# A change to a kernel

A Trainium2 kernel in raw Bass. Each change is traced through the code before it is run; then its result is given, and at the end why.

## The inputs

From the reference program:

~~~python
D_MODEL = 1024
BATCH = 1
SEQ = 256
DEPTH = 2
HEAD_DIM = 64
ROT_DIM = HEAD_DIM // 4
ROPE_THETA = 500000.0
NORM_EPS = 1e-6
NEG_INF = -1e30
MOBA_HEADS = 8
MOBA_BLOCK = 256
MOBA_TOPK = 3
MOBA_Q_CHUNK = 32
NSA_HEADS = 8
NSA_KV_HEADS = 2
NSA_GROUP = NSA_HEADS // NSA_KV_HEADS
NSA_CMP_LEN = 32
NSA_CMP_STRIDE = 16
NSA_CMP_HIDDEN = 256
NSA_SEL_BLOCK = 64
NSA_SEL_TOPK = 16
NSA_WINDOW = 512
NSA_Q_CHUNK = 32
NSA_FORCE = 1e4
DIFF_HEADS = 8
DIFF_QK_DIM = HEAD_DIM
DIFF_V_DIM = 2 * HEAD_DIM
DIFF_Q_CHUNK = 128
FFN_HIDDEN = -(-8 * D_MODEL // (3 * 256)) * 256
MOBA_W = MOBA_HEADS * HEAD_DIM
NSA_Q_W = NSA_HEADS * HEAD_DIM
NSA_KV_W = 3 * 2 * NSA_KV_HEADS * HEAD_DIM
NSA_GATE_W = 3 * NSA_HEADS
SPARSE_IN = 3 * MOBA_W + NSA_Q_W + NSA_KV_W + NSA_GATE_W
SPARSE_SPLITS = [MOBA_W, 2 * MOBA_W, 3 * MOBA_W, 3 * MOBA_W + NSA_Q_W, 3 * MOBA_W + NSA_Q_W + NSA_KV_W]
SPARSE_OUT = MOBA_W + NSA_Q_W
DIFF_OUT = DIFF_HEADS * DIFF_V_DIM
GRID_W = 64
CTX_LEN = 256
def setup_inputs(seed=0):
    out = dict(first_inputs(seed))
    for name, value in second_inputs(seed + 1).items():
        if name != "x":
            out[name + "_2"] = value
    return out
def setup_inputs(seed=0):
    import zlib
    import numpy as np
    out = dict(_drawn_inputs(seed))
    spreads = {}
    factors = {'attn_norm': 4.057,
     'moba_q_norm': 8.0,
     'moba_k_norm': 8.0,
     'nsa_q_norm': 8.0,
     'nsa_k_norm': 8.0,
     'nsa_cmp_pos': 7.296,
     'diff_q_norm': 8.0,
     'diff_k_norm': 8.0,
     'diff_out_norm': 5.885,
     'ctx_2': 4.216,
     'norm_g_2': 4.592,
     'pool_scale_2': 8.0,
     'attn_q_g_2': 28.529,
     'attn_k_g_2': 27.093,
     'final_g_2': 8.243}
    for name, (base, spread) in spreads.items():
        noise = np.random.default_rng([zlib.crc32(name.encode()), seed]).standard_normal(out[name].shape)
        drawn = base * np.exp(spread * noise) if base else spread * noise
        out[name] = __import__('jax').numpy.asarray(drawn.astype(out[name].dtype))
    for name, factor in factors.items():
        out[name] = (out[name] * factor).astype(out[name].dtype)
    return out
~~~

## The kernel

This version passes the check below. Parts that the changes do not touch are left out, as marked.

~~~python
from contextlib import ExitStack
import numpy as np
import concourse.bass as bass
from concourse import mybir
F32 = mybir.dt.float32
F32R = mybir.dt.float32r
BF16 = mybir.dt.bfloat16
I32 = mybir.dt.int32
ALU = mybir.AluOpType
ACT = mybir.ActivationFunctionType
AX = mybir.AxisListType.X
P = 128
D = 1024
S = 256
TT = S // P
KT = D // P
# ... lines 17 to 28 left out
SPLIT_SLOTS = 3
# ... lines 30 to 81 left out
def build(nc, x, c, positions, ada_w, ada_b, attn_norm, ffn_norm, ffn_w_gate, ffn_w_up, ffn_w_down,
# ... lines 83 to 88 left out
    with stack:
        def sb(name, shape, dt=F32):
            return stack.enter_context(nc.sbuf_tensor(name, shape, dt))
        sems = {}
        def sem(name):
            if name not in sems:
                sems[name] = stack.enter_context(nc.semaphore(name))
            return sems[name]
        res = sb("res", [P, 2, TT, D])
        hT_hi = sb("hT_hi", [P, KT, S], F32R)
        hT_lo = sb("hT_lo", [P, KT, S], F32R)
# ... lines 100 to 103 left out
        whi = sb("whi", [P, SPLIT_SLOTS, 2048], F32R)
        wlo = sb("wlo", [P, SPLIT_SLOTS, 2048], F32R)
        modrow = sb("modrow", [P, MOD_SLOTS, 256])
        gate_b = sb("gate_b", [P, D])
# ... lines 108 to 131 left out
        zero16 = sb("zero16", [1, 512], BF16)
        hbuf = sb("hbuf", [P, 2, 512])
# ... lines 134 to 142 left out
        ps = stack.enter_context(nc.psum_tensor("ps", [P, 8, 512], F32))
# ... lines 144 to 146 left out
        def wk(a, n):
            return work[:, a:a + n]
        ident = const("ident")
        D_BANKS = (4, 5, 6, 2)
        ADA_BANK = 7
        H_BANKS = (2, 0, 1, 3)
        T_BANKS = (6, 0, 1, 3)
        xn = wk(12288, 2048).rearrange("p (t n) -> p t n", t=TT)
        full = wk(14336, 2048).rearrange("p (k n) -> p k n", k=KT)
        hid = wk(0, 8192)
# ... lines 157 to 164 left out
        KC, KS, KW, VC, MV, VS, VW, NG = 1536, 1664, 1792, 1920, 2048, 2560, 2688, 2816
        r1 = wk(0, TT * 3072).rearrange("p (t n) -> p t n", t=TT)
        qt1 = wk(6144, 4096).rearrange("p (r n) -> p r n", r=16)
        kvc = wk(0, 2048).rearrange("p (t n) -> p t n", t=TT)
        kvl = wk(2048, 2048).rearrange("p (t n) -> p t n", t=TT)
        q3 = wk(4096, 2048).rearrange("p (t n) -> p t n", t=TT)
# ... lines 171 to 175 left out
        def seg(name, kind, srcs, count, width=1024):
            base = segs[-1]["base"] + segs[-1]["count"] if segs else 0
            segs.append(dict(name=name, kind=kind, srcs=srcs, count=count, base=base, width=width))
            return segs[-1]
# ... lines 180 to 186 left out
        for n in range(3):
            seg(f"in1_{n}", "row", [DFI[:, :, n * 1024:(n + 1) * 1024]], 4)
# ... lines 189 to 196 stand in the diff
        seg("q3", "row", [QKV[:, :, 0:1024]], 4)
        seg("kvl", "row", [QKV[:, :, 1024:2048]], 4)
# ... lines 199 to 201 left out
        by_name = {s_["name"]: s_ for s_ in segs}
# ... lines 203 to 206 left out
        def unit_parts(s_, i, dst):
# ... lines 208 to 220 left out
            if kind == "pair":
                at = (i // 2) * 256
                return [(dst, s_["srcs"][i % 2][:, :, at:at + 256])]
            at = i * 256
# ... lines 225 to 232 left out
        tile0_done, quarter_done = sem("tile0_done"), sem("quarter_done")
        raw_full = [sem(f"raw_full{j}") for j in range(RAW_SLOTS + 10)]
        hi_ready, lo_ready, unit_done = sem("hi_ready"), sem("lo_ready"), sem("unit_done")
        act_hi_ready, act_lo_ready = sem("act_hi_ready"), sem("act_lo_ready")
        def lo_wait(eng, u, half):
            eng.wait_ge(lo_ready, 2 * u + 1 + half)
        def down_index(u):
            return sum(max(0, min(s_["count"], u - s_["base"])) for s_ in segs if s_["kind"] == "down")
        def end_of(name):
            return by_name[name]["base"] + by_name[name]["count"] - 1
        hid_base, n_ = {}, 2
        for s_ in segs:
# ... lines 245 to 248 left out
        hid_done, hact_done = sem("hid_done"), sem("hact_done")
# ... lines 250 to 263 left out
        def units(n):
            for _ in range(n):
                ORDER.append(("w", counted["w"]))
                counted["w"] += 1
        def extras(n):
            for _ in range(n):
                ORDER.append(("a", counted["a"]))
                counted["a"] += 1
        def up_to(name, n=0):
            units(by_name[name]["base"] + n - counted["w"])
# ... lines 274 to 279 left out
        for _ in range(4):
# ... lines 281 to 288 left out
        for _ in range(4):
# ... lines 290 to 296 left out
        extras(4)
        up_to("up1", 3)
# ... lines 299 to 309 stand in the diff
        extras(4)
        up_to("out3", 2)
# ... lines 312 to 339 left out
        act_emptied, dve_emptied = sem("act_emptied"), sem("dve_emptied")
        act_count, dve_count = [0], [0]
        for kind_ in PANEL_KIND:
# ... lines 343 to 363 stand in the diff
                         qt1[:, 2 * g:2 * g + 2, :]) for g in range(8)]
            q = [([q3[:, t, r * P:(r + 1) * P] for r in (2 * g, 2 * g + 1) for t in range(TT)],
# ... lines 366 to 368 left out
        def sparse_source(r, t):
            if r < 8:
                return [r0[:, t, r * P:(r + 1) * P]]
            if 12 <= r < 14:
                at = (KS, KW)[r - 12]
# ... lines 374 to 376 left out
        SPARSE_TURNS = [(0, 0, "act"), (2, 1, "dve"), (4, 3, "act"), (6, 0, "dve"),
# ... lines 378 to 431 left out
        block = stack.enter_context(nc.Block())
# ... lines 433 to 492 left out
                    sp.wait_ge(sem("hT_ready"), len(HT_STEPS))
# ... lines 494 to 508 left out
        def _(act):
# ... lines 510 to 515 left out
            def link(ins):
                chained[0] += 1
                ins.then_inc(chain, 1)
                act.wait_ge(chain, chained[0])
# ... lines 520 to 524 left out
            def split_to(last):
                while split_next[0] <= min(last, UNITS - 1):
                    u = split_next[0]
                    split_next[0] += 1
                    raw_wait(act, "w", u)
                    if u >= SPLIT_SLOTS:
                        act.wait_ge(unit_done, u - SPLIT_SLOTS + 1)
                    for h in range(2):
                        split_half(u, h)
            def split_hidden(s_, i):
                u = s_["base"] + i
                d = down_index(u)
                act.wait_ge(hid_done, hid_base[s_["name"][4:]] + i + 1)
                if i >= 2:
                    act.wait_ge(unit_done, u - 1)
                nc.scalar.activation(act_hi[:, d % 2, :], hid[:, 512 * i:512 * i + 512], ACT.Copy).then_inc(act_hi_ready, 1)
            def hidden_out(s_, i):
                u = s_["base"] + i
                tag = s_["name"][2:]
                if s_["kind"] == "pair":
                    if i % 2:
                        return
# ... lines 547 to 562 stand in the diff
                last = end_of(name)
                for i in range(s_["count"]):
# ... lines 565 to 571 left out
                    split_to(min(u + 3, last + 1) if hold_last else u + 3)
                    if s_["kind"] != "down" and i < s_["count"] - 2:
# ... lines 574 to 579 stand in the diff
                act.wait_ge(dve_emptied, dve_count[panel + 1])
                for v, q in zip(views, squares_of(views, sq)):
# ... lines 582 to 594 left out
            def sparse_turn(g):
                r, bank, _ = SPARSE_TURNS[g]
                act.wait_ge(sem("turned0"), g + 1)
                nc.scalar.activation(qt0[:, r:r + 2, :].rearrange("p a b -> p (a b)"), ps[:, bank, :], ACT.Copy).then_inc(sem("turn_act0"), 1)
            def panel_rows(rows, col, width):
                act.wait_ge(tile0_done, ROW_PANELS.index(panel_no[0]) + 1)
                for h in range(2):
                    w = min(512, width - 512 * h)
                    nc.scalar.activation(rows[:, 0, col + 512 * h:col + 512 * h + w], ps[:, D_BANKS[h], 0:w], ACT.Copy).then_inc(act_emptied, 1)
            def next_panel():
                panel_no[0] += 1
            def norm_rows():
                n = norm_no[0]
                norm_no[0] += 1
# ... lines 609 to 620 stand in the diff
                def rooted(t):
                    act.wait_ge(sem("half_sum"), 2 * n + t + 1)
# ... lines 623 to 630 left out
                if n < len(NORMS):
                    act.wait_ge(sem("rstd0"), n + 1)
# ... lines 633 to 642 stand in the diff
                    elif b == 1 or n == 0 and b == 2:
# ... lines 644 to 650 stand in the diff
                    if n == 0 and b == 1:
                        split_to(1)
            def norm(held):
                norm_rows()
                norm_columns()
                split_to(held)
            def gate():
                e = gate_no[0]
                gate_no[0] += 1
                if e > 0:
                    act.wait_ge(dve_emptied, dve_count[res_panels[e - 1] + 1])
                for h in range(2):
                    act.wait_ge(gate_psum, 2 * e + h + 1)
                    nc.scalar.activation(gate_b[:, 512 * h:512 * h + 512], ps[:, gate_bank(e, h), :], ACT.Copy).then_inc(gate_copied, 1)
# ... lines 665 to 805 left out
            attention(1)
            out_turn(1)
# ... lines 808 to 824 stand in the diff
            next_panel()
            norm(end_of("kvc") + 3)
# ... lines 827 to 846 left out
        def _(pool):
            def bias(g):
# ... lines 849 to 854 left out
                for strm in range(2 if g >= 12 else 1):
                    pool.dma_start(modrow[strm:P:32, g % MOD_SLOTS, :], row).then_inc(bias_landed[g % MOD_SLOTS], 16)
            def bias_after(g):
                old = g - MOD_SLOTS
                if old % 3 == 2:
                    last = max(e for e, (l, strm, f) in enumerate(GATES) if (l, f) == (old // 6, old % 6 // 3))
                    pool.wait_ge(gate_psum, 2 * last + 2)
# ... lines 862 to 879 stand in the diff
            chain = sem("dve_chain")
            vector_no = [0]
            halved = [0]
            panel_no = [0]
            split_next = [0]
            norm_no = [0]
            gate_no = [0]
# ... lines 887 to 890 left out
            def need(count):
                dve.wait_ge(chain, count)
            def link(ins):
                need(put(ins))
# ... lines 895 to 922 left out
            def columns(l, f):
                dve.wait_ge(ada_turn, 2 * l + f + 1)
                for strm in range(2 if l >= 2 else 1):
                    src = ps[:, ADA_BANK, :].rearrange("p (w q j r) -> p w q j r", w=2, q=2, r=32)[:, :, :, :, strm]
                    for w in range(2):
                        dst = modT[:, l, strm, f, w, :].rearrange("p (j q) -> p q j", q=2)
                        ins = nc.vector.tensor_copy(dst, src[:, w])
                link(ins)
                g = 16 * f + 8 * l if l < 2 else 32 + (l - 2) * 16 + 8 * f
                for strm in range(2 if l >= 2 else 1):
                    ins = nc.vector.scalar_tensor_tensor(out=modA[:, l, strm, f, :], in0=modT[:, l, strm, f, 1, :], scalar=1.0,
                                                         in1=paramT[:, g:g + 8], op0=ALU.add, op1=ALU.mult)
                ins.then_inc(mod_ready, 1)
                dve.wait_ge(mod_ready, 2 * l + f + 1)
            def split_to(last):
                while split_next[0] <= min(last, UNITS - 1):
                    u = split_next[0]
                    split_next[0] += 1
                    w = unit_width(seg_of(u))
                    for h in range(2):
                        part = slice(h * w // 2, (h + 1) * w // 2)
                        dve.wait_ge(hi_ready, 2 * u + h + 1)
                        nc.vector.tensor_tensor(wlo[:, u % SPLIT_SLOTS, part], raw_view("w", u)[:, part], whi[:, u % SPLIT_SLOTS, part].bitcast(F32),
                                                ALU.subtract).then_inc(lo_ready, 1)
            def split_hidden(s_, i):
                d = down_index(s_["base"] + i)
                dve.wait_ge(act_hi_ready, d + 1)
                nc.vector.tensor_tensor(act_lo[:, d % 2, :], hid[:, 512 * i:512 * i + 512], act_hi[:, d % 2, :].bitcast(F32), ALU.subtract).then_inc(act_lo_ready, 1)
            def hidden_out(s_, i):
# ... lines 952 to 954 left out
                n = i // 2
                hb = hid_base[s_["name"][2:]]
# ... lines 957 to 964 stand in the diff
                    u = s_["base"] + i
                    if s_["kind"] == "down":
                        if i + 2 < s_["count"]:
                            split_hidden(s_, i + 2)
                    elif i >= s_["count"] - 2:
                        hidden_out(s_, i)
                        split_hidden(seg_of(last + 1), i - s_["count"] + 2)
# ... lines 972 to 979 stand in the diff
                s_ = by_name[name]
                last = end_of(name)
# ... lines 982 to 989 left out
            def panel_rows(rows, col, width):
                dve.wait_ge(unit_done, panel_end[panel_no[0]])
                panel_no[0] += 1
                for h in range(2):
                    w = min(512, width - 512 * h)
                    nc.vector.tensor_copy(rows[:, 1, col + 512 * h:col + 512 * h + w], ps[:, D_BANKS[2 + h], 0:w]).then_inc(dve_emptied, 1)
            def half_sum(t):
                n = norm_no[0]
# ... lines 998 to 1012 stand in the diff
                if norm_no[0] > 0:
                    dve.wait_ge(sem("hT_ready"), len(HT_STEPS) * norm_no[0])
                for t in range(TT):
                    for h in range(2):
                        q, cols = 2 * t + h, slice(512 * h, 512 * h + 512)
                        if q == 3:
                            if follow:
                                half_sum(0)
# ... lines 1021 to 1029 stand in the diff
                link(nc.vector.tensor_scalar(nwt_i[:, at:at + n], x.bitcast(I32), 1, None, ALU.logical_shift_right))
                link(nc.vector.tensor_scalar(y.bitcast(I32), nwt_i[:, at:at + n], -1.0, float(0x5F3759DF), ALU.mult, ALU.add))
# ... lines 1032 to 1036 left out
            def norm_rows():
# ... lines 1038 to 1042 left out
                strm = NORMS[n][0] if n < len(NORMS) else 0
# ... lines 1044 to 1062 left out
                link(stepped(1))
                if n < len(NORMS):
# ... lines 1065 to 1093 stand in the diff
                        split_to(1)
                        vector_half(1)
                        columns_half(1)
            def norm(held, vectors=1):
                norm_rows()
                norm_columns()
                split_to(held - 1)
                vector_out(vectors)
                split_to(held)
            def head_norm(layer, h, parts):
                views, width, sq, g, _ = heads_of(layer, h)
# ... lines 1105 to 1425 left out
            def rows_scaled(lo, hi):
                at, n = 2 * TT * lo, 2 * TT * (hi - lo)
# ... lines 1428 to 1438 left out
            out_turn(1)
            row_segment("out1", hold=1)
# ... lines 1441 to 1462 stand in the diff
            norm(end_of("kvc") + 3)
            def turned_heads(n, t):
# ... lines 1465 to 1470 left out
                dve.wait_ge(dve_emptied, dve_count[panel + 1])
# ... lines 1472 to 1478 left out
            def roots(n):
                views, width, sq, _, _ = heads_of(3, n)
# ... lines 1481 to 1527 left out
        def _(pe):
# ... lines 1529 to 1539 left out
            def fed_wait(k):
                if fed[0] is not None and k in fed[0][2]:
                    if k == 1 and fed[0][3] is not None:
                        fed[0][3]()
                    pe.wait_ge(fed[0][0], fed[0][1] + fed[0][2].index(k) + 1)
            def bank7_wait():
                if bank7[0] is not None:
                    pe.wait_ge(*bank7[0])
# ... lines 1548 to 1591 left out
            def columns(l, f):
                g = 6 * l + 3 * f
                assert EXTRA[extra_no[0] - 1][2] == 3 or EXTRA[extra_no[0] - 1] == ("cmp", 1, 1)
                pe.wait_ge(mod_rows, sum(1 for e in EXTRA[:extra_no[0]] if e[0] != "cmp" and e[2] == 3))
                bank7_wait()
                for w in range(2):
                    for q in range(2):
                        ins = nc.tensor.transpose(ps[:, ADA_BANK, (2 * w + q) * P:(2 * w + q + 1) * P], modrow[:, (g + w) % MOD_SLOTS, q * P:(q + 1) * P], ident)
                ins.then_inc(ada_turn, 1)
                bank7[0] = (mod_ready, 2 * l + f + 1)
            def unit_wait(u, half):
                lo_wait(pe, u, half)
            def three(dst, s_hi, s_lo, m_hi, m_lo, start, stop, skip=False):
                mm(dst, s_hi, m_hi, start=start, stop=False, skip_group_check=skip)
                mm(dst, s_hi, m_lo, start=False, stop=False, skip_group_check=skip)
                return mm(dst, s_lo, m_hi, start=False, stop=stop, skip_group_check=skip)
            def emptied(n, t):
                if n == 0:
                    return
                if gate_out[0] is not None:
                    pe.wait_ge(*gate_out[0])
                if t == 0:
# ... lines 1614 to 1620 stand in the diff
                s_ = by_name[name]
                n = panel_no[0]
                panel_no[0] += 1
                w = s_["width"]
                for i in range(4):
                    u = s_["base"] + i
                    res_kind = PANEL_KIND[n] == "res"
                    for t, h, kk in BY_TILE if i == 0 or i == 3 and not res_kind else BY_QUARTER if i == 3 else BY_K:
                        k = 2 * i + kk
                        if t == 0 and h == 0:
                            fed_wait(k)
                            unit_wait(u, kk)
# ... lines 1633 to 1637 left out
                        c0 = kk * w + 512 * h
# ... lines 1639 to 1644 left out
                    ins.then_inc(unit_done, 1)
# ... lines 1646 to 1648 left out
            def hidden_unit(s_, i):
                u = s_["base"] + i
                hb = hid_base[s_["name"][2:]]
                unit_wait(u, 0)
                if s_["kind"] == "pair":
                    which, v = (hact_done if i % 2 == 0 else hid_done), hb + i // 2 - 1
                else:
                    which, v = hact_done, hb + i - 3
# ... lines 1657 to 1684 stand in the diff
                for t in range(TT):
                    emptied(n0, t)
                tag = s_["name"][4:]
                hb = hid_base[tag] + by_name["up" + tag]["count"] // (2 if by_name["up" + tag]["kind"] == "pair" else 1)
                pe.wait_ge(hact_done, hb)
                for q in range(4):
                    mm(ps[:, D_BANKS[q], :], zero16[0:1, 0:P], zero16[0:1, :], start=True, stop=False, skip_group_check=True)
                def unit(i):
# ... lines 1693 to 1696 left out
                    for t, h, kk in BY_QUARTER if last else BY_K:
                        if t == 0 and h == 0:
                            unit_wait(u, kk)
                        c0 = kk * 1024 + 512 * h
# ... lines 1701 to 1703 left out
                        if last and kk == 1 and (t, h) != (1, 1):
                            ins.then_inc(quarter_done, 1)
# ... lines 1706 to 1740 stand in the diff
                for h in range(2):
                    for c_ in range(2):
                        j = 2 * h + c_
                        sl = const("sel1" if strm else "sel0")
                        if c_:
                            pe.wait_ge(sem("gate_half"), gate_no[0] * 2 - 1 + h)
# ... lines 1747 to 1755 stand in the diff
                    if g >= 4:
                        which = "turn_act" if g % 2 == 0 else "turn_dve"
# ... lines 1758 to 2018 left out
            row_segment("out1")
# ... lines 2020 to 2053 stand in the diff
            vector_units(4)
            norm()
# ... lines 2056 to 2073 left out
def kernel(**inputs):
# ... lines 2075 to 2080 left out
    consts, pool_mats = shape_constants()
# ... lines 2082 to 2088 left out
~~~

## The check

Each version is built for the chip and then run in the instruction-level simulator with its race detector on. The run must end, and the outputs must be finite and agree with the reference within bounds. A version can fail by a data race, a semaphore race, a deadlock, NaN or inf, wrong values, a read of memory that it has not written, or a refusal by the build. The simulator fills memory that was never written with NaN and refuses most reads of bytes that still belong to an earlier tile.

## Change 1, to the kernel above

~~~diff
--- before.py
+++ after.py
@@ -189,8 +189,9 @@
         seg("out1", "row", [rows_of(diff_w_out[0])], 4)
         seg("up1", "pair", [rows_of(ffn_w_gate[1]), rows_of(ffn_w_up[1])], 22)
         seg("down1", "down", [rows_of(ffn_w_down[1])], 11)
+        for s_ in (1, 0):
+            seg(f"pool{s_}", "pool", [pool_w_2[0]], 1)
         for s_ in range(2):
-            seg(f"pool{s_}", "pool", [pool_w_2[0]], 1)
             seg(f"up2{s_}", "up", [rows_of(mlp_w1_2[0])], 16)
             seg(f"down2{s_}", "down", [rows_of(mlp_w2_2[0])], 16)
         seg("kvc", "row", [QKV[:, :, 1024:2048]], 4)
@@ -299,11 +300,17 @@
         for _ in range(12):
             extras(1)
             units(1)
-        for s_ in range(2):
-            up_to(f"up2{s_}")
-            extras(4)
-            up_to(f"up2{s_}", 2)
-            extras(4)
+        up_to("up1", 16)
+        for _ in range(4):
+            extras(1)
+            units(1)
+        up_to("up20", 2)
+        extras(4)
+        for first in (6, 11):
+            up_to("up20", first)
+            for _ in range(4):
+                extras(1)
+                units(1)
         up_to("kvc", 1)
         extras(4)
         up_to("q3", 2)
@@ -343,21 +350,28 @@
             act_count.append(act_count[-1] + (2 if kind_ == "rows" else 0))
             dve_count.append(dve_count[-1] + (2 if kind_ == "rows" else 4))
         PANEL_SEGS = ["in0_0", "in0_1", "in0_2", "out0", "down0", "in1_0", "in1_1", "in1_2", "out1", "down1",
-                      "pool0", "down20", "pool1", "down21", "kvc", "q3", "kvl", "out3", "down3"]
+                      "pool1", "pool0", "down20", "down21", "kvc", "q3", "kvl", "out3", "down3"]
         panel_end = [by_name[n_]["base"] + by_name[n_]["count"] for n_ in PANEL_SEGS]
         gate_psum, gate_copied = sem("gate_psum"), sem("gate_copied")
-        NORMS = [(0, 0, 0), (0, 0, 1), (0, 1, 0), (0, 1, 1), (0, 2, 0), (0, 2, 1), (1, 2, 0), (1, 2, 1),
+        NORMS = [(0, 0, 0), (0, 0, 1), (0, 1, 0), (0, 1, 1), (1, 2, 0), (0, 2, 0), (0, 2, 1), (1, 2, 1),
                  (1, 3, 0), (0, 3, 0), (0, 3, 1)]
-        RESIDUALS_BEFORE = [0, 1, 2, 3, 4, 5, 6, 7, 8, 8, 9, 10]
-        GATES = [(0, 0, 0), (0, 0, 1), (1, 0, 0), (1, 0, 1), (2, 0, 0), (2, 0, 1), (2, 1, 0), (2, 1, 1), (3, 0, 0), (3, 0, 1)]
+        RESIDUALS_BEFORE = [0, 1, 2, 3, 0, 4, 6, 5, 8, 7, 9, 10]
+        GATES = [(0, 0, 0), (0, 0, 1), (1, 0, 0), (1, 0, 1), (2, 1, 0), (2, 0, 0), (2, 0, 1), (2, 1, 1), (3, 0, 0), (3, 0, 1)]
+        POOL_GATES = (4, 5)
         res_panels = [n for n, k_ in enumerate(PANEL_KIND) if k_ == "res"]
         ROW_PANELS = [n for n, k_ in enumerate(PANEL_KIND) if k_ == "rows"]
         HT_STEPS = (0, 1, 2, 4, 6)
         GATE_UNIT = 2
         def gate_bank(e, h):
-            return h if e == 0 else D_BANKS[h]
-        COLUMNS_AT = {("up0", 7): (1, 0), ("up1", 12): (2, 0), ("up21", 5): (3, 0)}
-        PLAIN = (4, 6)
+            return h if e == 0 or e in POOL_GATES else D_BANKS[h]
+        COLUMNS_AT = {("up0", 7): (1, 0), ("up1", 12): (2, 0), ("up1", 18): (2, 1), ("up21", 5): (3, 0)}
+        PLAIN = (4, 5)
+        def t_bank(n, b):
+            return {4: (3, 0, 1, 3), 5: (7, 3, 0, 1), 7: (0, 1, 3, 0)}.get(n, T_BANKS)[b]
+        def h_bank(name, i):
+            return (H_BANKS if name != "up21" else (0, 1, 3, 2))[i % 4]
+        HOSTED = {"up0": tuple(range(4)), "up1": tuple(range(12)) + (13, 14, 15, 16), "up20": (3, 4, 5, 6, 8, 9, 10, 11)}
+        ADDED = {"up0": (3,), "up1": (3, 7, 11, 17), "up20": (7, 12)}
         def q_groups(stage):
             if stage == 1:
                 return [([r1[:, t, r * P:(r + 1) * P] for r in (2 * g, 2 * g + 1) for t in range(TT)],
@@ -547,16 +561,16 @@
                     n = i // 2
                     act.wait_ge(unit_done, u + 1)
                     act.wait_ge(hid_done, hid_base[tag] + n - 1)
-                    nc.scalar.activation(hbuf[:, n % 2, :], ps[:, H_BANKS[i % 4], :], ACT.Silu).then_inc(hact_done, 1)
+                    nc.scalar.activation(hbuf[:, n % 2, :], ps[:, h_bank(s_["name"], i), :], ACT.Silu).then_inc(hact_done, 1)
                 else:
                     act.wait_ge(unit_done, u + 1)
                     b = i % 2
                     act.wait_ge(hid_done, hid_base[tag] + i - 1)
-                    nc.scalar.activation(hbuf[:, b, :], ps[:, H_BANKS[i % 4], :], ACT.Relu).then_inc(hact_done, 1)
+                    nc.scalar.activation(hbuf[:, b, :], ps[:, h_bank(s_["name"], i), :], ACT.Relu).then_inc(hact_done, 1)
                     act.wait_ge(hact_done, hid_base[tag] + i + 1)
                     at = 512 * i
                     nc.scalar.activation(hid[:, at:at + 512], hbuf[:, b, :], ACT.Square).then_inc(hid_done, 1)
-            def stream(name, hold_last=False):
+            def stream(name, hold_last=False, hooks=None):
                 s_ = by_name[name]
                 if s_["kind"] == "down":
                     act.wait_ge(hid_done, hid_base[name[4:]] + s_["count"])
@@ -574,6 +588,8 @@
                         hidden_out(s_, i)
                         if i == GATE_UNIT + 1:
                             gate()
+                    if hooks is not None and i in hooks:
+                        hooks[i]()
             def square_heads(layer, n):
                 views, _, sq, _, panel = heads_of(layer, n)
                 act.wait_ge(act_emptied, act_count[panel + 1])
@@ -609,12 +625,12 @@
                 strm = NORMS[n][0] if n < len(NORMS) else 0
                 if n > 0:
                     act.wait_ge(sem("hT_ready"), len(HT_STEPS) * n)
-                if n == 6:
+                if n == 4:
                     act.wait_ge(sem("ctx_landed"), 16)
                 junk = full.rearrange("p (q a) n -> p q (a n)", q=4)
                 nc.scalar.activation(root[:, 4:5], mark[:, 3:4], ACT.Sqrt)
                 def square(t, h):
-                    if n > 0:
+                    if n > 0 and n != 4:
                         act.wait_ge(sem("res_ready"), 4 * RESIDUALS_BEFORE[n] - 3 + 2 * t + h)
                     nc.scalar.activation(junk[:, 2 * t + h, :], res[:, strm, t, 512 * h:512 * h + 512], ACT.Square, scale=1.0 / 32.0,
                                          accum_out=sums[:, n % 2, t, h:h + 1]).then_inc(sem("squares"), 1)
@@ -633,10 +649,10 @@
                     for h in range(2):
                         cols = slice(512 * h, 512 * h + 512)
                         nc.scalar.activation(xn[:, 0, cols], res[:, strm, 0, cols], ACT.Identity, bias=0.0, scale=rstat[:, 0:1]).then_inc(sem("xn_ready0"), 1)
-            def norm_columns():
+            def norm_columns(blocks=(1, 2, 3)):
                 n = norm_no[0] - 1
                 strm, l, f = NORMS[n]
-                for b in (1, 2, 3):
+                for b in blocks:
                     act.wait_ge(sem("xT_psum"), 4 * n + b + 1)
                     if n == 0 and b == 1:
                         act.wait_ge(sem("mod_half"), 1)
@@ -644,7 +660,7 @@
                         act.wait_ge(mod_ready, 2 * l + f + 1)
                     for k in (2 * b, 2 * b + 1):
                         shift = 0.0 if n in PLAIN else modT[:, l, strm, f, 0, k:k + 1]
-                        ins = nc.scalar.activation(full[:, k, :], ps[:, T_BANKS[b], (k % 2) * S:(k % 2 + 1) * S], ACT.Identity,
+                        ins = nc.scalar.activation(full[:, k, :], ps[:, t_bank(n, b), (k % 2) * S:(k % 2 + 1) * S], ACT.Identity,
                                                    bias=shift, scale=modA[:, l, strm, f, k:k + 1])
                     link(ins)
                     nc.scalar.activation(hT_hi[:, 2 * b:2 * b + 2, :], full[:, 2 * b:2 * b + 2, :], ACT.Copy).then_inc(sem("hT_hi_act"), 1)
@@ -808,17 +824,21 @@
             row_segment("out1", hold=1)
             next_panel()
             norm(end_of("out1") + 3)
+            inside = {1: norm_rows, 3: lambda: norm_columns((1, 2)), 4: lambda: norm_columns((3,))}
             stream("up1")
-            stream("down1", hold_last=True)
+            stream("down1", hold_last=True, hooks=inside)
             next_panel()
-            for s_ in range(2):
-                norm(end_of("down1" if s_ == 0 else "down20") + 3)
-                gate_no[0] += 1
-                next_panel()
-                norm(end_of(f"pool{s_}") + 3)
-                stream(f"up2{s_}")
-                stream(f"down2{s_}", hold_last=True)
-                next_panel()
+            gate_no[0] += 2
+            norm(end_of("pool1") + 2)
+            next_panel()
+            next_panel()
+            norm(end_of("pool0") + 3)
+            stream("up20")
+            stream("down20", hooks=inside)
+            next_panel()
+            stream("up21")
+            stream("down21", hold_last=True)
+            next_panel()
             norm(end_of("down21") + 3)
             row_segment("kvc")
             panel_rows(kvc, 0, 1024)
@@ -862,18 +882,18 @@
                 else:
                     pool.wait_ge(ada_turn, old // 3 + 1)
                 bias(g)
-            def pool_loads(name):
-                lo_wait(pool, by_name[name]["base"] + by_name[name]["count"] - 1, 1)
-                pool.dma_start(wk(0, 2048), pool_mats).then_inc(sem("pool_landed"), 16)
-                pool.dma_start(wk(2048, D), pool_scale_2[0:1].to_broadcast([P, D])).then_inc(sem("pool_landed"), 16)
+            def pool_loads():
+                lo_wait(pool, by_name["up1"]["base"] + 3, 1)
+                pool.dma_start(wk(8192, 2048), pool_mats).then_inc(sem("pool_landed"), 16)
+                pool.dma_start(wk(10240, D), pool_scale_2[0:1].to_broadcast([P, D])).then_inc(sem("pool_landed"), 16)
             pool.wait_ge(sem("modrow_zero"), 1)
             for g in range(MOD_SLOTS):
                 bias(g)
-            for g in range(9, 23):
+            for g in range(9, 21):
                 bias_after(g)
-            pool_loads("down1")
-            pool_loads("down20")
-            bias_after(23)
+            pool_loads()
+            for g in range(21, 24):
+                bias_after(g)
         @block.vector
         def _(dve):
             chained = [0]
@@ -957,8 +977,8 @@
                 dve.wait_ge(unit_done, u + 1)
                 dve.wait_ge(hact_done, hb + n + 1)
                 at = 512 * n
-                nc.vector.tensor_tensor(hid[:, at:at + 512], ps[:, H_BANKS[i % 4], :], hbuf[:, n % 2, :], ALU.mult).then_inc(hid_done, 1)
-            def stream(name, hold_last=False):
+                nc.vector.tensor_tensor(hid[:, at:at + 512], ps[:, h_bank(s_["name"], i), :], hbuf[:, n % 2, :], ALU.mult).then_inc(hid_done, 1)
+            def stream(name, hold_last=False, hooks=None):
                 s_ = by_name[name]
                 last = end_of(name)
                 for i in range(s_["count"]):
@@ -972,8 +992,10 @@
                     split_to(min(u + 3, last + 1) if hold_last else u + 3)
                     if s_["kind"] != "down" and i < s_["count"] - 2:
                         hidden_out(s_, i)
-                    if name == "up1" and i in (3, 7, 11) or name == "up0" and i == 3:
+                    if name in ADDED and i in ADDED[name]:
                         vector_out()
+                    if hooks is not None and i in hooks:
+                        hooks[i]()
                     if (name, i) in COLUMNS_AT:
                         columns(*COLUMNS_AT[(name, i)])
             def row_segment(name, hold=2, heads=None):
@@ -998,15 +1020,16 @@
                 halved[0] = 2 * n + t + 1
                 dve.wait_ge(sem("squares"), 4 * n + 2 * t + 1)
                 nc.vector.tensor_scalar(root[:, 2 + t:3 + t], sums[:, n % 2, t, 0:1], EPS, None, ALU.add).then_inc(sem("half_sum"), 1)
-            def residual(strm, follow=True):
+            def residual(strm, follow=True, late=False):
                 n = panel_no[0]
                 panel_no[0] += 1
                 quarters = 3 * res_panels.index(n)
                 dve.wait_ge(quarter_done, quarters + 1)
                 e = gate_no[0]
                 gate_no[0] += 1
-                if GATES[e][0] == 2 and GATES[e][2] == 0:
-                    dve.wait_ge(sem("pool_gate"), 2 * (GATES[e][1] + 1))
+                gate_at = hbuf[:, :, :].rearrange("p a n -> p (a n)") if e == 4 else gate_b
+                if e in POOL_GATES:
+                    dve.wait_ge(sem("pool_gate"), 2 * (POOL_GATES.index(e) + 1))
                 else:
                     dve.wait_ge(gate_copied, 2 * sum(1 for g in GATES[:e + 1] if not (g[0] == 2 and g[2] == 0)))
                 tmp = xn
@@ -1021,9 +1044,11 @@
                             dve.wait_ge(unit_done, panel_end[n])
                         elif q:
                             dve.wait_ge(quarter_done, quarters + q + 1)
-                        nc.vector.tensor_tensor(tmp[:, t, cols], ps[:, D_BANKS[q], :], gate_b[:, cols], ALU.mult).then_inc(dve_emptied, 1)
-                        dve.wait_ge(dve_emptied, dve_count[n] + q + 1)
-                        nc.vector.tensor_tensor(res[:, strm, t, cols], res[:, strm, t, cols], tmp[:, t, cols], ALU.add).then_inc(sem("res_ready"), 1)
+                        nc.vector.tensor_tensor(tmp[:, t, cols], ps[:, D_BANKS[q], :], gate_at[:, cols], ALU.mult).then_inc(dve_emptied, 1)
+                        for q_ in range(4) if late and q == 3 else (q,) if not late else ():
+                            t_, cols_ = q_ // 2, slice(512 * (q_ % 2), 512 * (q_ % 2) + 512)
+                            dve.wait_ge(dve_emptied, dve_count[n] + q_ + 1)
+                            nc.vector.tensor_tensor(res[:, strm, t_, cols_], res[:, strm, t_, cols_], tmp[:, t_, cols_], ALU.add).then_inc(sem("res_ready"), 1)
                 dve.wait_ge(sem("res_ready"), 4 * gate_no[0])
             def rsqrt(n, at=0):
                 x, y, z = stat[:, at:at + n], rstat[:, at:at + n], nwt[:, at:at + n]
@@ -1065,29 +1090,32 @@
                     for h in range(2):
                         cols = slice(512 * h, 512 * h + 512)
                         nc.vector.tensor_scalar(xn[:, 1, cols], res[:, strm, 1, cols], y[1], None, ALU.mult).then_inc(sem("xn_ready1"), 1)
-            def norm_columns():
+            def pool_gate(e):
+                dve.wait_ge(sem("pool_landed"), 32)
+                for h in range(2):
+                    dve.wait_ge(gate_psum, 2 * e + h + 1)
+                    dst = hbuf[:, h, :] if e == 4 else gate_b[:, 512 * h:512 * h + 512]
+                    nc.vector.tensor_tensor(dst, ps[:, gate_bank(e, h), :], wk(10240 + 512 * h, 512), ALU.mult).then_inc(sem("pool_gate"), 1)
+            def norm_columns(blocks=(0, 1, 2, 3)):
                 n = norm_no[0] - 1
                 strm, l, f = NORMS[n]
-                if n in PLAIN:
-                    s_ = (n - 4) // 2
-                    dve.wait_ge(sem("pool_landed"), 32 * (s_ + 1))
-                    for h in range(2):
-                        dve.wait_ge(gate_psum, 2 * (4 + 2 * s_) + h + 1)
-                        nc.vector.tensor_tensor(gate_b[:, 512 * h:512 * h + 512], ps[:, D_BANKS[h], :], wk(2048 + 512 * h, 512), ALU.mult).then_inc(sem("pool_gate"), 1)
                 def modulated(k):
-                    src = ps[:, T_BANKS[k // 2], (k % 2) * S:(k % 2 + 1) * S]
+                    src = ps[:, t_bank(n, k // 2), (k % 2) * S:(k % 2 + 1) * S]
                     if n in PLAIN:
                         return nc.vector.tensor_scalar(full[:, k, :], src, modA[:, l, strm, f, k:k + 1], None, ALU.mult)
                     return nc.vector.tensor_scalar(full[:, k, :], src, modA[:, l, strm, f, k:k + 1], modT[:, l, strm, f, 0, k:k + 1], ALU.mult, ALU.add)
                 def low(ks):
                     assert ks.stop - ks.start <= 2
                     nc.vector.tensor_tensor(hT_lo[:, ks, :], full[:, ks, :], hT_hi[:, ks, :].bitcast(F32), ALU.subtract).then_inc(sem("hT_ready"), 1)
-                dve.wait_ge(sem("xT_psum"), 4 * n + 1)
-                for k in (0, 1):
-                    link(modulated(k))
-                    link(nc.vector.tensor_copy(hT_hi[:, k:k + 1, :], full[:, k:k + 1, :]))
-                    low(slice(k, k + 1))
-                for b in (1, 2, 3):
+                if 0 in blocks:
+                    dve.wait_ge(sem("xT_psum"), 4 * n + 1)
+                    for k in (0, 1):
+                        link(modulated(k))
+                        link(nc.vector.tensor_copy(hT_hi[:, k:k + 1, :], full[:, k:k + 1, :]))
+                        low(slice(k, k + 1))
+                for b in blocks:
+                    if b == 0:
+                        continue
                     dve.wait_ge(sem("hT_hi_act"), 3 * n + b)
                     low(slice(2 * b, 2 * b + 2))
                     if n == 0 and b == 1:
@@ -1441,22 +1469,29 @@
             residual(0)
             norm(end_of("out1") + 3)
             stream("up1")
-            stream("down1", hold_last=True)
-            residual(0)
+            def first_rows():
+                pool_gate(4)
+                norm_rows()
+            stream("down1", hold_last=True, hooks={2: first_rows, 3: lambda: norm_columns((0, 1, 2)), 4: lambda: norm_columns((3,))})
             for n, table in ((0, turn_q), (1, turn_k)):
                 g = gains2[:, n, :].rearrange("p (c b s d) -> p c b s d", c=1, b=2, s=2)
                 for f, (trig_, part) in enumerate((("ax_cos", 0), ("ax_sin", 1), ("ax_cos", 1), ("ax_sin", 0))):
                     nc.vector.tensor_tensor(table[:, f], const(trig_).rearrange("p (t b d) -> p t b d", t=TT, b=2),
                                             g[:, :, :, part, :].to_broadcast([P, TT, 2, 32]), ALU.mult)
-            for s_ in range(2):
-                norm(end_of("down1" if s_ == 0 else "down20") + 3)
-                if s_ == 0:
-                    columns(2, 1)
-                residual(s_)
-                norm(end_of(f"pool{s_}") + 3)
-                stream(f"up2{s_}")
-                stream(f"down2{s_}", hold_last=True)
-                residual(s_, follow=s_ == 1)
+            residual(0)
+            norm_rows()
+            pool_gate(5)
+            norm_columns()
+            split_to(end_of("pool1") + 2)
+            residual(1, follow=False, late=True)
+            residual(0)
+            norm(end_of("pool0") + 3)
+            stream("up20")
+            stream("down20", hooks={2: norm_rows, 3: lambda: norm_columns((0, 1, 2)), 4: lambda: norm_columns((3,))})
+            residual(0, follow=False)
+            stream("up21")
+            stream("down21", hold_last=True)
+            residual(1)
             norm(end_of("down21") + 3)
             row_segment("kvc")
             panel_rows(kvc, 0, 1024)
@@ -1614,7 +1649,7 @@
                     if act_count[n]:
                         pe.wait_ge(act_emptied, act_count[n])
                     if PANEL_KIND[n - 1] == "res":
-                        pe.wait_ge(dve_emptied, dve_count[n])
+                        pe.wait_ge(dve_emptied, dve_count[n] - 2)
                 elif dve_count[n]:
                     pe.wait_ge(dve_emptied, dve_count[n])
             def row_segment(name, hook=None):
@@ -1657,28 +1692,28 @@
                 pe.wait_ge(which, v)
                 zeroed = i == 0
                 if zeroed:
-                    mm(ps[:, H_BANKS[0], :], zero16[0:1, 0:P], zero16[0:1, :], start=True, stop=False, skip_group_check=True)
+                    mm(ps[:, h_bank(s_["name"], 0), :], zero16[0:1, 0:P], zero16[0:1, :], start=True, stop=False, skip_group_check=True)
                 for f, k in [(f, k) for k in range(KT) for f in range(2)] if zeroed else [(f, k) for f in range(2) for k in range(KT)]:
                     if f == 0 and zeroed:
                         fed_wait(k)
                     if f == 0 and k == KT // 2:
                         unit_wait(u, 1)
                     c0 = k * 256 + f * P
-                    ins = three(ps[:, H_BANKS[i % 4], f * S:(f + 1) * S], whi[:, u % SPLIT_SLOTS, c0:c0 + P], wlo[:, u % SPLIT_SLOTS, c0:c0 + P], hT_hi[:, k, :], hT_lo[:, k, :],
+                    ins = three(ps[:, h_bank(s_["name"], i), f * S:(f + 1) * S], whi[:, u % SPLIT_SLOTS, c0:c0 + P], wlo[:, u % SPLIT_SLOTS, c0:c0 + P], hT_hi[:, k, :], hT_lo[:, k, :],
                                 k == 0 and not zeroed, k == KT - 1 and not zeroed, zeroed)
                 ins.then_inc(unit_done, 1)
             def up_segment(name):
                 s_ = by_name[name]
                 for i in range(s_["count"]):
                     hidden_unit(s_, i)
-                    if name == "up1" and i < 12 or name == "up0" and i < 4:
+                    if name in HOSTED and i in HOSTED[name]:
                         vector_units()
                     if i == GATE_UNIT:
                         gate()
                     if (name, i) in COLUMNS_AT:
                         columns(*COLUMNS_AT[(name, i)])
                 fed[0] = None
-            def down_segment(name):
+            def down_segment(name, hooks=None):
                 s_ = by_name[name]
                 n0 = panel_no[0]
                 panel_no[0] += 1
@@ -1706,35 +1741,64 @@
                     ins.then_inc(unit_done, 1)
                 for i in range(s_["count"]):
                     unit(i)
+                    if hooks is not None and i in hooks:
+                        hooks[i]()
+            def norm_block(n, b):
+                mats = wk(8192, 2048).rearrange("p (g j n) -> p g j n", g=4, j=TT)
+                if b % 2 == 0:
+                    pe.wait_ge(sem("xn_ready0"), 2 * n + 1 + b // 2)
+                    pe.wait_ge(sem("xn_ready1"), 2 * n + 1 + b // 2)
+                if (n, b) in ((4, 1), (4, 2), (5, 2), (5, 3)):
+                    pe.wait_ge(sem("pool_gate"), b if n == 4 else b + 1)
+                if (n, b) in ((4, 3), (7, 3)):
+                    pe.wait_ge(sem("hT_ready"), len(HT_STEPS) * n + 2)
+                if (n, b) == (5, 0):
+                    bank7_wait()
+                    bank7[0] = (sem("hT_ready"), len(HT_STEPS) * n + 2)
+                for k in (2 * b, 2 * b + 1):
+                    for t in range(TT):
+                        if n in PLAIN:
+                            ins = mm(ps[:, t_bank(n, b), (k % 2) * S:(k % 2 + 1) * S], xn[:, t, k * P:(k + 1) * P], mats[:, b, t, :],
+                                     start=(t == 0), stop=(t == TT - 1))
+                        else:
+                            ins = nc.tensor.transpose(ps[:, t_bank(n, b), (k % 2) * S + t * P:(k % 2) * S + (t + 1) * P], xn[:, t, k * P:(k + 1) * P], ident)
+                ins.then_inc(sem("xT_psum"), 1)
             def norm():
                 n = norm_no[0]
                 norm_no[0] += 1
-                strm = NORMS[n][0]
                 if n in PLAIN:
-                    pe.wait_ge(sem("pool_landed"), 32 * (1 if n == 4 else 2))
-                mats = wk(0, 2048).rearrange("p (g j n) -> p g j n", g=4, j=TT)
-                def block(b):
-                    if b % 2 == 0:
-                        pe.wait_ge(sem("xn_ready0"), 2 * n + 1 + b // 2)
-                        pe.wait_ge(sem("xn_ready1"), 2 * n + 1 + b // 2)
-                    for k in (2 * b, 2 * b + 1):
-                        for t in range(TT):
-                            if n in PLAIN:
-                                ins = mm(ps[:, T_BANKS[b], (k % 2) * S:(k % 2 + 1) * S], xn[:, t, k * P:(k + 1) * P], mats[:, b, t, :],
-                                         start=(t == 0), stop=(t == TT - 1))
-                            else:
-                                ins = nc.tensor.transpose(ps[:, T_BANKS[b], (k % 2) * S + t * P:(k % 2) * S + (t + 1) * P], xn[:, t, k * P:(k + 1) * P], ident)
-                    ins.then_inc(sem("xT_psum"), 1)
+                    pe.wait_ge(sem("pool_landed"), 32)
                 for b in range(3):
-                    block(b)
-                fed[0] = (sem("hT_ready"), len(HT_STEPS) * n, HT_STEPS, lambda: block(3))
+                    norm_block(n, b)
+                fed[0] = (sem("hT_ready"), len(HT_STEPS) * n, HT_STEPS, lambda: norm_block(n, 3))
+            def pool_unit(name):
+                u = by_name[name]["base"]
+                n = panel_no[0]
+                panel_no[0] += 1
+                unit_wait(u, 1)
+                for t in range(TT):
+                    emptied(n, t)
+                    for g in range(4):
+                        for kk in range(2):
+                            k = 2 * g + kk
+                            if t == 0:
+                                fed_wait(k)
+                            ins = three(ps[:, D_BANKS[2 * t + g // 2], (g % 2) * 256:(g % 2 + 1) * 256], hT_hi[:, k, t * P:(t + 1) * P], hT_lo[:, k, t * P:(t + 1) * P],
+                                        whi[:, u % SPLIT_SLOTS, k * 256:(k + 1) * 256], wlo[:, u % SPLIT_SLOTS, k * 256:(k + 1) * 256], kk == 0, kk == 1)
+                        if (t, g) in ((0, 1), (0, 3), (1, 1)):
+                            ins.then_inc(quarter_done, 1)
+                ins.then_inc(unit_done, 1)
+                fed[0] = None
             def gate():
                 l, strm, f = GATES[gate_no[0]]
                 e = gate_no[0]
                 gate_no[0] += 1
-                pooled = l == 2 and f == 0
                 n = panel_no[0]
-                if e > 0:
+                if e == 4:
+                    pe.wait_ge(hid_done, hid_base["1"] + 11)
+                elif e == 5:
+                    pe.wait_ge(sem("hT_ready"), len(HT_STEPS) * 5)
+                elif e > 0:
                     for t in range(TT):
                         emptied(n, t)
                 pe.wait_ge(mod_rows, 6 * l + 3 * f + 3)
@@ -1747,9 +1811,7 @@
                         ins = mm(ps[:, gate_bank(e, h), 256 * c_:256 * (c_ + 1)], sl[32 * j:32 * j + 32, :], modrow[32 * j:32 * j + 32, (6 * l + 3 * f + 2) % MOD_SLOTS, :],
                                  start=True, stop=True)
                         ins.then_inc(gate_psum if c_ else sem("gate_half"), 1)
-                if pooled:
-                    gate_out[0] = (sem("pool_gate"), 2 * strm + 2)
-                else:
+                if e not in POOL_GATES:
                     gate_out[0] = (gate_copied, 2 * sum(1 for g in GATES[:e + 1] if not (g[0] == 2 and g[2] == 0)))
             def turns(stage):
                 for g, (srcs, _) in enumerate(q_groups(stage)):
@@ -2020,34 +2082,28 @@
             vector_units(4)
             norm()
             up_segment("up1")
-            down_segment("down1")
-            for strm in range(2):
-                gate()
-                vector_units(4)
-                norm()
-                s_ = by_name[f"pool{strm}"]
-                u = s_["base"]
-                n = panel_no[0]
-                panel_no[0] += 1
-                unit_wait(u, 1)
-                for t in range(TT):
-                    emptied(n, t)
-                    for g in range(4):
-                        for kk in range(2):
-                            k = 2 * g + kk
-                            if t == 0:
-                                fed_wait(k)
-                            ins = three(ps[:, D_BANKS[2 * t + g // 2], (g % 2) * 256:(g % 2 + 1) * 256], hT_hi[:, k, t * P:(t + 1) * P], hT_lo[:, k, t * P:(t + 1) * P],
-                                        whi[:, u % SPLIT_SLOTS, k * 256:(k + 1) * 256], wlo[:, u % SPLIT_SLOTS, k * 256:(k + 1) * 256], kk == 0, kk == 1)
-                        if (t, g) in ((0, 1), (0, 3), (1, 1)):
-                            ins.then_inc(quarter_done, 1)
-                    if (t, strm) == (0, 0):
-                        columns(2, 1)
-                ins.then_inc(unit_done, 1)
-                vector_units(4)
-                norm()
-                up_segment(f"up2{strm}")
-                down_segment(f"down2{strm}")
+            def blocks_inside(first):
+                n = norm_no[0]
+                if first:
+                    for b in range(3):
+                        norm_block(n, b)
+                else:
+                    norm_block(n, 3)
+                    norm_no[0] += 1
+            inside = {3: lambda: blocks_inside(True), 4: lambda: blocks_inside(False)}
+            pe.wait_ge(sem("pool_landed"), 32)
+            down_segment("down1", {1: gate, **inside})
+            gate()
+            pool_unit("pool1")
+            norm()
+            pool_unit("pool0")
+            vector_units(4)
+            norm()
+            up_segment("up20")
+            down_segment("down20", inside)
+            pe.wait_ge(sem("hT_ready"), len(HT_STEPS) * 8)
+            up_segment("up21")
+            down_segment("down21")
             vector_units(4)
             norm()
             row_segment("kvc")
~~~

### Trace

1. Hunks in order.
- Segments: `pool1`, `pool0` now both follow `down1`; then `up20`, `down20`, `up21`, `down21`.
- `ORDER`: 4 extras move into `up1`, 4 stay before the norm of `up20`, 8 go into `up20`.
- Tables: `PANEL_SEGS`, `NORMS`, `RESIDUALS_BEFORE`, `GATES`, `gate_bank`, `COLUMNS_AT`, `PLAIN`, `t_bank`, `h_bank`, `HOSTED`, `ADDED`.
- ACT: `h_bank` reads; `stream` gains `hooks`; the `ctx_landed` wait moves to norm 4; `norm_columns` takes blocks; new main order.
- Pool queue: one `pool_loads` into `wk(8192, 2048)` and `wk(10240, D)`; bias order changed.
- DVE: `hooks`, late residual, `pool_gate` into `hbuf` or `gate_b`, blocks, new main order.
- PE: `emptied` with `- 2`, hooks in `down_segment`, `norm_block`, `pool_unit`, gate waits, new main order.

2. Extras count. Before, after the first four of `up1`, the consumer took 12 in `up1` and 2 x (4 + 4) around the pools: 28. After, `HOSTED["up1"]` has 12 + 4 = 16, then `vector_units(4)`, then 8 in `up20`: 28. In `ORDER`, units 16 to 19 of `up1` carry one extra each and are taken after units 13 to 16, a lead of three as in the earlier twelve. `up20` 6 to 9 match hosts 3 to 6, and 11 to 14 match 8 to 11. The totals agree.

3. Gate and residual numbering. Residuals run out0, down0, out1, down1, pool1, pool0, down20, down21, so e = 4 is `(2, 1, 0)` and e = 5 is `(2, 0, 0)`. ACT does `gate_no[0] += 2`, so `up20` takes e = 6. Norm 5 needs residual 4, norm 6 needs 6, norm 7 (stream 1) needs 5, norm 8 needs 8, norm 9 (stream 0) needs 7. These match `RESIDUALS_BEFORE`.

4. PSUM for norm 4 inside `down1`. D banks 4, 5, 6, 2 hold the open accumulation. Gate 4 uses banks 0 and 1 after `pe.wait_ge(hid_done, hid_base["1"] + 11)`, so the H banks have been read. Norm 4 uses 3, 0, 1, 3; blocks 1 and 2 wait for `pool_gate` 1 and 2, and block 3 waits for `hT_ready` 22, after block 0 has been read from bank 3. No shared bank is left without a wait.

5. Is `hbuf` safe as the gate of e = 4? `pool_gate(4)` writes it only after `gate_psum` 9 and 10, and PE issued those after all 11 products of `up1` had completed. ACT writes it again in `up20`, after units that depend on norm 6, hence after the pool1 residual. It closes.

6. Work memory. `hid` ends at 8192; the matrices take 8192 to 10240, the scale 10240 to 11264, `xn` starts at 12288. `lo_wait` on `up1` unit 3 follows the first `up1` unit by way of the slot wait of ACT, so PE has finished layer 1 attention. No conflict is visible in the printed layout.

7. The hooks need a cross-engine walk. In `down1`, with base B and 11 units, ACT runs `inside = {1: norm_rows, 3: ..., 4: ...}` and DVE runs `hooks={2: first_rows, 3: ..., 4: ...}`. Both execute the hook at the end of iteration i, after `split_to(min(u + 3, last + 1) if hold_last else u + 3)`.
- Position on entry: `up1` is streamed without hold, so its last trip leaves both engines split through B + 2.
- Trip 0: ACT splits B + 3. Trip 1: ACT splits B + 4, then enters `norm_rows` for n = 4.

8. What does ACT wait for in that `norm_rows`? It issues four squares of `res[:, 1]` after `ctx_landed`. At the body level of the function stands `if n < len(NORMS): act.wait_ge(sem("rstd0"), n + 1)`, so ACT needs `rstd0` at 5 before scaling `xn` by `rstat`. `rooted` also waits `half_sum` at `2 * n + t + 1`, 9 and 10. Those are made by DVE: `half_sum` carries `.then_inc(sem("half_sum"), 1)` and `norm_rows` on DVE raises `rstd0`.

9. Could DVE have made them earlier? The out1 `residual(0)` precedes `norm(end_of("out1") + 3)`, so its `half_sum(0)` belongs to n = 3. The `residual(0)` of `down1` comes after the stream, and by then norm 4 must be over. Therefore the only producer for n = 4 is `first_rows`, which DVE reaches at the end of its trip 2.

10. What must DVE pass before the end of trip 2? Its trip 2 has u = B + 2 and `split_to(B + 5)`; `last + 1` is B + 11, so the min does not bite. For unit B + 5 and h = 0 the line is `dve.wait_ge(hi_ready, 2 * u + h + 1)`, that is 2(B + 5) + 1. ACT has split units 0 to B + 4 when it enters its hook, two halves each: `hi_ready` stands at 2(B + 5), one short. ACT splits B + 5 only in its own trip 2, which follows the hook it is blocked in.

11. Can the split counters of the two engines differ? ACT `norm(held)` ends with `split_to(held)`, and DVE `norm` also ends with `split_to(held)`; both streams use the same formula. The body of `split_half` and the first lines of the ACT loop are left out, but the `hi_ready` target `2 * u + h + 1` demands exactly two increments per unit in order, and the printed ACT loop calls `split_half` for h in 0, 1. Nothing printed lets ACT run one unit further. The wait of DVE in trip 2 for `split_hidden(s_, 4)`, on `act_hi_ready`, would add a second edge if ACT mirrors that call; this is not needed for the cycle.

12. Does another engine break the cycle? PE can finish units 0 to 2, run gate 4 after unit 1, and in unit 3 or in hook 3 wait for splits or `xn_ready0`. PE increments neither `rstd0` nor `hi_ready`. The Pool queue raises neither. The Trainium skill's overview page states that each engine has its own instruction stream and that engines synchronize only through semaphores, so ACT cannot skip past a blocked wait in its own program to reach the later split. The cycle is ACT on `rstd0` or `half_sum`, DVE on `hi_ready`.

13. The remaining places, briefly. `down20` uses the same `inside` on ACT and `{2: norm_rows, ...}` on DVE without hold, so it repeats the same cycle later. `emptied` with `- 2` lets t = 0 write banks 4 and 5 after quarters 0 and 1 of the residual, and t = 1 still waits for all four. Norm 5 in bank 7 is guarded by `bank7_wait`. The late residual adds all four quarters at q = 3 and raises `res_ready` by four. These close.

14. Ranking. The ordering, bank and memory checks show no earlier fault. The offset between the ACT hook at 1 and the DVE hook at 2 is met on every schedule, in the third trip of `down1`. The forecast is a hang: ACT waits for a statistic that DVE can make only after a split that ACT has still to issue.

Verdict before the run: it deadlocks (chance of passing: 6 in 100).

### Result

The version deadlocked.

~~~text
DeadlockException: Deadlock detected!
simulate(): machine quiescent with 8 timeline(s) still parked — deadlock:
  Core 0: DVE waits for ACT, ACT waits for DVE.
  Core 0: DVE is stuck at I-4503 (TensorTensor, kernel.py:970): act_hi_ready (Sem119) is 15 and must be >= 16. ACT I-1667 (Activation, kernel.py:554) would add 1, but comes 8 instructions after I-1656, where ACT is stuck; 54 more instructions would add to it.
  Core 0: ACT is stuck at I-1656 (EventSemaphore, just before kernel.py:640): half_sum (Sem185) is 8 and must be >= 9. DVE I-4514 (TensorScalarPtr, kernel.py:1022) would add 1, but comes 6 instructions after I-4503, where DVE is stuck; 15 more instructions would add to it.
  Core 0: SP is stuck at I-431 (DMACopy, kernel.py:471): lo_ready (Sem117) is 184 and must be >= 186. DVE I-4505 (TensorTensor, kernel.py:965) would add 1, but comes 1 instruction after I-4503, where DVE is stuck; 239 more instructions would add to it.
  Core 0: PL is stuck at I-2955 (DMACopy, kernel.py:876): gate_psum (Sem138) is 10 and must be >= 12. PE I-10999 (Matmult, kernel.py:1811) would add 1, but comes 195 instructions after I-10784, where PE is stuck; 9 more instructions would add to it.
  Core 0: PE is stuck at I-10784 (EventSemaphore, just before kernel.py:1761): xn_ready0 (Sem188) is 8 and must be >= 9. ACT I-1663 (Activation, kernel.py:651) would add 1, but comes 5 instructions after I-1656, where ACT is stuck; 13 more instructions would add to it.
~~~

## Trying a fix

Step 10: ACT waits for half_sum 9 in hook 1, before its trip 2; DVE waits for act_hi_ready 16, raised there. Key 2 cures both streams. Separately, PE defers norm 5's block 3 behind pool0's split and emptied waits, while DVE needs that block before either: issue it in norm.

~~~diff
--- before.py
+++ after.py
@@ -825,5 +825,5 @@
             next_panel()
             norm(end_of("out1") + 3)
-            inside = {1: norm_rows, 3: lambda: norm_columns((1, 2)), 4: lambda: norm_columns((3,))}
+            inside = {2: norm_rows, 3: lambda: norm_columns((1, 2)), 4: lambda: norm_columns((3,))}
             stream("up1")
             stream("down1", hold_last=True, hooks=inside)
@@ -1769,7 +1769,7 @@
                 if n in PLAIN:
                     pe.wait_ge(sem("pool_landed"), 32)
-                for b in range(3):
+                for b in range(4 if n == 5 else 3):
                     norm_block(n, b)
-                fed[0] = (sem("hT_ready"), len(HT_STEPS) * n, HT_STEPS, lambda: norm_block(n, 3))
+                fed[0] = (sem("hT_ready"), len(HT_STEPS) * n, HT_STEPS, None if n == 5 else lambda: norm_block(n, 3))
             def pool_unit(name):
                 u = by_name[name]["base"]
~~~

ACT now issues its third-trip split and hidden copy before waiting for DVE, in both down streams, and PE reaches hook 3 afterwards. Norm 5 finishes without pool0; bank 1 is still guarded by pool_gate 4, and fed_wait accepts None. Semaphore totals stay unchanged. The remaining risk is a race or bank fault in the large reordering that the deadlock hid, possibly in left-out lines such as the vector units. Chance of passing: 76 in 100.

The patched version deadlocked.

~~~text
DeadlockException: Deadlock detected!
simulate(): machine quiescent with 48 timeline(s) still parked — deadlock:
  core 0 I-11170: parked on DeviceAcquire { device: Engine { engine: PE, component: WAIT_STAGE }, role: OTHER, parts: DeviceParts { mask: 65535, mode: 0 } }
  core 0 I-11170: parked on SemWait { wait: SyncWait { sync_type: semaphore, id: 105, ant_name: Some("raw_full3"), wait_mode: sem_ge_imm, wait_value: Some(720), wait_reg: None }, receive_overhead_ns: 29 }
  core 0 I-11171: parked on DeviceAcquire { device: Engine { engine: PE, component: WAIT_STAGE }, role: OTHER, parts: DeviceParts { mask: 65535, mode: 0 } }
  core 0 I-11172: parked on DeviceAcquire { device: Engine { engine: PE, component: WAIT_STAGE }, role: OTHER, parts: DeviceParts { mask: 65535, mode: 0 } }
[cut]
~~~

### A second try, on top of the first

The first fault is gone: PE passes I-10784 and I-10999 and is now, by instruction count, likely in vector_units(4) before norm 6. The cut message shows PE at I-11170 waiting for raw_full3 to reach 720. ORDER puts these four extras after up20's units 0 and 1. The change holds norm 5 at end_of("pool1") + 2, which is unit 0; before it, the hold of end_of("down1") + 3 reached unit 1. Unit 1 is split only after norm 6's columns, which need PE past the extras. With likely four raw slots, the fourth extra needs unit 1's slot, so the load waits for that split. The extras must follow the last unit already split. up_to("up20", 1) gives that, as up_to("kvc", 1) does after down21; raising both holds would also serve, with more lines.

~~~diff
--- before.py
+++ after.py
@@ -305,5 +305,5 @@
             extras(1)
             units(1)
-        up_to("up20", 2)
+        up_to("up20", 1)
         extras(4)
         for first in (6, 11):
~~~

The fourth extra then reuses the slot of unit 0, which norm 5 has split, so PE reaches norm 6 and the later splits follow as for kvc. The number of loads and the later extras, placed after units 5 and 10, stay as they were. The slot count and the release of extras are in left-out lines, and up20, down20 and up21 have not run yet, so a later race or hang remains possible. Chance of passing: 77 in 100.

The patched version passed the check.

The pass confirms the patched version as a whole, and it was not run on a chip. The last two runs differ by the one line in `ORDER`, so they show its effect; the two hunks of the first try were not run apart. The slot count, the release of extras and PE's place in `vector_units(4)` were guesses at left-out lines. The first try cites "Step 10" for `act_hi_ready`; that step names `hi_ready`, step 11 `act_hi_ready`. The patch cures the faults by order. It gives up ACT's one-trip lead into `norm_rows`, norm 5's block 3 inside `pool0`, and one unit's load ahead of the four extras. The printed lines show no further place.

## Why change 1 failed

The rule comes from the code: no stream may wait for what another has queued behind a wait that the first meets only later in its own order. Before the change, both engines ran `norm` after the whole down stream, with the same splits behind them, so no half of a norm stood between two trips.

Norm 5 has the same rule. `norm_columns` on DVE precedes the split of `pool0` and the residual of `pool1`, yet `pool_unit("pool0")` waited for both before the `fed_wait` that issued block 3. Before the change, the split of a pool unit and the residual of the panel before it came ahead of the norm that feeds it. This cycle is read from the printed code; no run stopped at it.

The second run stopped PE at `raw_full3`, and moving the four extras by one unit cured it, so the rule here is about loads. Extras that PE consumes before a norm must stand in `ORDER` behind no unit whose raw slot they need and whose split comes after that norm. The shorter hold of norm 5 broke this; the number of raw slots and the wait that frees one are in left-out lines, so the exact edge is inferred.

The Trainium skill's overview page says that engines have their own instruction streams and synchronize only through semaphores, so a chip would likely hang too (not run).

The trace in hindsight. Steps 7 to 9 decided it: hook 1 on ACT against hook 2 on DVE. Step 12 is false in "DVE on `hi_ready`": DVE stops earlier, at `act_hi_ready`. The arithmetic of step 10 holds, but that wait is not reached. Step 11 named the true edge and left it conditional, since lines of ACT's loop are left out; the result settles it.

Step 13 rightly names the repeat in `down20`, and the patched version moves ACT's hook to 2 in both streams through one shared table. Its "These close" missed the cycle over block 3 of norm 5.

Step 2 compared how many extras are loaded and consumed, and their lead inside `up1` and `up20`. It did not set the four before norm 6 against the last unit split by then, which is where the second run stopped. Step 14's "no earlier fault" is right in time, but the first hang hid two later ones beside the repeat in `down20`. Step 6 rested on unseen attention lines.

To carry over. When work is hooked into loops that several engines run in parallel, compare the hook's trip number on each engine, and list what the later engine must still receive from the earlier one before its hook. Where a block is issued lazily inside a later consumer, check what that consumer waits for first. Where a hold is shortened, compare the load order with the last unit split at that point, not only the totals.
